# A change to a kernel

A Trainium2 kernel in Tile. Each change is traced through the code before it is run; then its result is given, and at the end why.

## The reference

~~~python
import math
import jax, jax.numpy as jnp
from jax import lax
import numpy as np
D_MODEL = 1024
BATCH = 1
SEQ = 2048
DEPTH = 1
D_CONV = D_MODEL
CONV_K = 3
D_SSM = D_MODEL
SSM_HEAD_DIM = 64
SSM_HEADS = D_SSM // SSM_HEAD_DIM
SSM_GROUPS = 2
HEADS_PER_GROUP = SSM_HEADS // SSM_GROUPS
D_STATE = 128
SSM_CONV_K = 4
CHUNK = 128
SSM_CONV_DIM = D_SSM + 2 * SSM_GROUPS * D_STATE
D_MIX = D_CONV + D_SSM
IN_COLS = 3 * D_CONV + D_SSM + SSM_CONV_DIM + SSM_HEADS
D_FF = 4 * D_MODEL
EPS = 1e-6
kernel_name = "hybrid_shortconv_ssd_parallel_groups"
def _rmsnorm(x, g):
    xf = x.astype(jnp.float32)
    y = xf * lax.rsqrt(jnp.mean(xf * xf, axis=-1, keepdims=True) + EPS)
    return (y * g.astype(jnp.float32)).astype(x.dtype)
def _causal_depthwise_conv(u, w):
    k, ch = w.shape
    return lax.conv_general_dilated(
        u, w[:, None, :].astype(u.dtype), window_strides=(1,), padding=[(k - 1, 0)],
        dimension_numbers=("NWC", "WIO", "NWC"), feature_group_count=ch)
def _ssd_chunked(x, dt, a, b, c):
    bsz, t = x.shape[:2]
    nc = t // CHUNK
    g, e, p, n = SSM_GROUPS, HEADS_PER_GROUP, SSM_HEAD_DIM, D_STATE
    xdt = (x * dt[..., None]).reshape(bsz, nc, CHUNK, g, e, p)
    adt = (dt * a).reshape(bsz, nc, CHUNK, g, e).transpose(0, 1, 3, 4, 2)
    bc = b.reshape(bsz, nc, CHUNK, g, n)
    cc = c.reshape(bsz, nc, CHUNK, g, n)
    cs = jnp.cumsum(adt, axis=-1)
    mask = jnp.tril(jnp.ones((CHUNK, CHUNK), dtype=bool))
    seg = jnp.where(mask, cs[..., :, None] - cs[..., None, :], -jnp.inf)
    decay_ls = jnp.exp(seg)
    scores = jnp.einsum("bclgn,bcsgn->bcgls", cc, bc)
    m = scores[:, :, :, None] * decay_ls
    y_diag = jnp.einsum("bcgels,bcsgep->bclgep", m, xdt)
    decay_to_end = jnp.exp(cs[..., -1:] - cs)
    states = jnp.einsum("bclgn,bcgel,bclgep->bcgepn", bc, decay_to_end, xdt)
    chunk_decay = jnp.exp(cs[..., -1])
    def step(carry, inp):
        s_c, d_c = inp
        return carry * d_c[..., None, None] + s_c, carry
    init = jnp.zeros((bsz, g, e, p, n), jnp.float32)
    _, prev = lax.scan(step, init, (jnp.moveaxis(states, 1, 0), jnp.moveaxis(chunk_decay, 1, 0)))
    prev = jnp.moveaxis(prev, 0, 1)
    y_off = jnp.einsum("bclgn,bcgepn,bcgel->bclgep", cc, prev, jnp.exp(cs))
    return (y_diag + y_off).reshape(bsz, t, SSM_HEADS, p)
def setup_inputs(seed: int = 0) -> dict:
    key = jax.random.key(seed)
    ks = jax.random.split(key, 20)
    f32 = jnp.float32
    nrm = lambda k, s, scale: jax.random.normal(k, s, f32) * scale
    gain = lambda k, s: 1.0 + 0.02 * jax.random.normal(k, s, f32)
    x = jax.random.normal(ks[0], (BATCH, SEQ, D_MODEL), f32)
    dt_min, dt_max = 1e-3, 1e-1
    u = jax.random.uniform(ks[6], (DEPTH, SSM_HEADS), f32)
    dt0 = jnp.exp(u * (math.log(dt_max) - math.log(dt_min)) + math.log(dt_min))
    dt_bias = dt0 + jnp.log(-jnp.expm1(-dt0))
    a_log = jnp.log(jax.random.uniform(ks[7], (DEPTH, SSM_HEADS), f32, 1.0, 16.0))
    return {
        "x": x,
        "norm_mix_pre": gain(ks[1], (DEPTH, D_MODEL)),
        "w_in": nrm(ks[2], (DEPTH, D_MODEL, IN_COLS), D_MODEL ** -0.5),
        "conv_a_w": nrm(ks[3], (DEPTH, CONV_K, D_CONV), CONV_K ** -0.5),
        "ssm_conv_w": nrm(ks[4], (DEPTH, SSM_CONV_K, SSM_CONV_DIM), SSM_CONV_K ** -0.5),
        "ssm_conv_b": nrm(ks[5], (DEPTH, SSM_CONV_DIM), 0.02),
        "dt_bias": dt_bias,
        "a_log": a_log,
        "d_skip": gain(ks[8], (DEPTH, SSM_HEADS)),
        "conv_out_norm": gain(ks[9], (DEPTH, D_CONV)),
        "ssm_out_norm": gain(ks[10], (DEPTH, D_SSM)),
        "w_out": nrm(ks[11], (DEPTH, D_MIX, D_MODEL), D_MIX ** -0.5),
        "norm_mix_post": gain(ks[12], (DEPTH, D_MODEL)),
        "norm_mlp_pre": gain(ks[13], (DEPTH, D_MODEL)),
        "w_up": nrm(ks[14], (DEPTH, D_MODEL, D_FF), D_MODEL ** -0.5),
        "w_down": nrm(ks[15], (DEPTH, D_FF, D_MODEL), D_FF ** -0.5),
        "norm_mlp_post": gain(ks[16], (DEPTH, D_MODEL)),
    }
def reference(x, norm_mix_pre, w_in, conv_a_w, ssm_conv_w, ssm_conv_b, dt_bias, a_log, d_skip,
              conv_out_norm, ssm_out_norm, w_out, norm_mix_post, norm_mlp_pre, w_up, w_down,
              norm_mlp_post):
    bsz, t, _ = x.shape
    split_at = [D_CONV, 2 * D_CONV, 3 * D_CONV, 3 * D_CONV + D_SSM,
                3 * D_CONV + D_SSM + SSM_CONV_DIM]
    for i in range(DEPTH):
        h = _rmsnorm(x, norm_mix_pre[i])
        proj = jnp.einsum("btd,de->bte", h, w_in[i])
        x_a, c_a, b_a, z, xbc, dt_raw = jnp.split(proj, split_at, axis=-1)
        y_a = b_a * _causal_depthwise_conv(c_a * x_a, conv_a_w[i])
        y_a = _rmsnorm(y_a, conv_out_norm[i])
        xbc = _causal_depthwise_conv(xbc, ssm_conv_w[i]) + ssm_conv_b[i].astype(xbc.dtype)
        xbc = jax.nn.silu(xbc)
        xs, bs, cs_ = jnp.split(xbc, [D_SSM, D_SSM + SSM_GROUPS * D_STATE], axis=-1)
        xs = xs.reshape(bsz, t, SSM_HEADS, SSM_HEAD_DIM).astype(jnp.float32)
        bs = bs.reshape(bsz, t, SSM_GROUPS, D_STATE).astype(jnp.float32)
        cs_ = cs_.reshape(bsz, t, SSM_GROUPS, D_STATE).astype(jnp.float32)
        dt = jax.nn.softplus(dt_raw.astype(jnp.float32) + dt_bias[i].astype(jnp.float32))
        a = -jnp.exp(a_log[i].astype(jnp.float32))
        y_s = _ssd_chunked(xs, dt, a, bs, cs_) + d_skip[i].astype(jnp.float32)[:, None] * xs
        y_s = y_s.reshape(bsz, t, D_SSM) * jax.nn.silu(z.astype(jnp.float32))
        y_s = _rmsnorm(y_s.reshape(bsz, t, SSM_GROUPS, D_SSM // SSM_GROUPS),
                       ssm_out_norm[i].reshape(SSM_GROUPS, D_SSM // SSM_GROUPS))
        y_s = y_s.reshape(bsz, t, D_SSM).astype(x.dtype)
        mix = jnp.einsum("bte,ed->btd", jnp.concatenate([y_a, y_s], axis=-1), w_out[i])
        x = x + _rmsnorm(mix, norm_mix_post[i])
        h = _rmsnorm(x, norm_mlp_pre[i])
        f = jnp.square(jax.nn.relu(jnp.einsum("btd,df->btf", h, w_up[i])))
        f = jnp.einsum("btf,fd->btd", f, w_down[i])
        x = x + _rmsnorm(f, norm_mlp_post[i])
    return x
_first_inputs = setup_inputs
def setup_inputs(seed=0):
    import zlib
    import numpy as np
    out = dict(_first_inputs(seed))
    spreads = {}
    factors = {'ssm_conv_b': 3.595,
     'd_skip': 8.0,
     'conv_out_norm': 5.491,
     'ssm_out_norm': 5.501,
     'norm_mix_post': 3.878,
     'norm_mlp_pre': 4.113,
     'norm_mlp_post': 4.954}
    for name, (base, spread) in spreads.items():
        noise = np.random.default_rng([zlib.crc32(name.encode()), seed]).standard_normal(out[name].shape)
        drawn = base * np.exp(spread * noise) if base else spread * noise
        out[name] = __import__('jax').numpy.asarray(drawn.astype(out[name].dtype))
    for name, factor in factors.items():
        out[name] = (out[name] * factor).astype(out[name].dtype)
    return out
_narrow_inputs = setup_inputs
def setup_inputs(seed=0):
    out = dict(_narrow_inputs(seed))
    wider = {'d_skip': 5.22,
     'conv_out_norm': 4.34,
     'ssm_out_norm': 4.44,
     'norm_mix_post': 3.07,
     'norm_mlp_pre': 3.43,
     'norm_mlp_post': 4.14}
    for name, times in wider.items():
        mean = out[name].mean()
        out[name] = (mean + times * (out[name] - mean)).astype(out[name].dtype)
    return out
_drawn_inputs = setup_inputs
def setup_inputs(seed=0):
    import zlib
    import numpy as np
    out = dict(_drawn_inputs(seed))
    spreads = {}
    factors = {}
    for name, (base, spread) in spreads.items():
        noise = np.random.default_rng([zlib.crc32(name.encode()), seed]).standard_normal(out[name].shape)
        drawn = base * np.exp(spread * noise) if base else spread * noise
        out[name] = __import__('jax').numpy.asarray(drawn.astype(out[name].dtype))
    for name, factor in factors.items():
        out[name] = (out[name] * factor).astype(out[name].dtype)
    return out
~~~

## The kernel

This version passes the check below. Parts that the changes do not touch are left out, as marked.

~~~python
from contextlib import ExitStack
import concourse.bass as bass
import concourse.tile as tile
from concourse import mybir
from concourse._compat import with_exitstack
from concourse.masks import make_identity
F32 = mybir.dt.float32
F32R = mybir.dt.float32r
AF = mybir.ActivationFunctionType
ALU = mybir.AluOpType
PSUM = bass.MemoryType.PSUM
DRAM = bass.MemoryType.DRAM
P = 128
T = 2048
D = 1024
KT = D // P
TB = 512
NB = T // TB
TT = TB // P
H = 16
HG = 8
HD = 64
FF = 4096
EPS = 1e-6
W = TT * H
C_GPRE, C_GMLP, C_GOUT, C_CA, C_CS, C_CB, C_DSK = 0, 8, 16, 32, 56, 104, 116
C_N = 124
C_ALL = 1536
BUFS = {
    "mm": 3, "ax": 5,
    "dtk": 1, "raw": 6, "wh": 9, "wl": 9, "hh": 8, "hl": 8, "xt": 6, "xtok": 2,
# ... lines 32 to 38 stand in the diff
                 chan, rows, hrow, out):
    nc = tc.nc
    V, S, G, PE, SY = nc.vector, nc.scalar, nc.gpsimd, nc.tensor, nc.sync
    sb = ctx.enter_context(tc.tile_pool(name="sb"))
    ps = ctx.enter_context(tc.tile_pool(name="ps", space=PSUM))
    dram = ctx.enter_context(tc.tile_pool(name="dram", bufs=1, space=DRAM))
    def big(tag, dt=F32):
        return sb.tile([P, 512], dt, tag=tag, name=tag, bufs=BUFS.get(tag, 1))
    def bank(tag="ax"):
        return ps.tile([P, 512], F32, tag=tag, name=tag, bufs=BUFS[tag])
    cst = sb.tile([P, C_ALL], F32, name="cst", bufs=1)
    used = [0]
    def cols(n, *dims):
        size = n
        for d in dims:
            size *= d
        a = cst[:, used[0]:used[0] + size]
        used[0] += size
        assert used[0] <= C_ALL
        return a.rearrange("p (a b) -> p a b", a=n) if dims else a
    ident, tri, after = cols(P), cols(P), cols(P)
    make_identity(nc, ident)
    ones, mhalf = cols(1), cols(TT)
    G.memset(ones, 1.0)
    G.memset(mhalf, -0.5)
    G.memset(tri, 1.0)
    G.affine_select(out=tri, in_=tri, pattern=[[1, P]], base=0, channel_multiplier=-1,
                    compare_op=ALU.is_ge, fill=0.0)
    G.memset(after, 1.0)
    G.affine_select(out=after, in_=after, pattern=[[-1, P]], base=-1, channel_multiplier=1,
                    compare_op=ALU.is_ge, fill=0.0)
    sel = cols(H)
    V.tensor_add(sel[:32], ident[:32, 0:H], ident[:32, H:2 * H])
    cp = cols(C_N)
    halo_a, halo_s = cols(KT, 2), cols(12, 3)
    G.memset(halo_a, 0.0)
    G.memset(halo_s, 0.0)
    x1_d = [dram.tile([P, D], F32, name=f"x1_{t}") for t in range(T // P)]
    h2_d = [dram.tile([P, KT, TB], F32, name=f"h2_{b}") for b in range(NB)]
    cs_d = [dram.tile([W, P], F32, name=f"cs{b}") for b in range(NB)]
    def split_half(src, tail=False):
        raw = big("raw")
        SY.dma_start(raw.rearrange("p (a b) -> p a b", a=src.shape[1]), src)
        hi, lo = big("twh" if tail else "wh", F32R), big("twl" if tail else "wl", F32R)
        S.copy(hi, raw)
        V.tensor_sub(lo, raw, hi.bitcast(F32))
        return hi, lo
    def split_cols(w, parts=(0, 1)):
        return [split_half(w[:, 4 * i:4 * i + 4, :]) for i in parts]
    def split_down(ff, tail=False):
        return [split_half(w_down[ff][:, j:j + 1, :], tail=tail) for j in range(2)]
    def rsqrt(dst, ss, n, tmp):
        V.tensor_scalar(tmp, ss, 1.0 / n, EPS, op0=ALU.mult, op1=ALU.add)
        G.tensor_tensor(dst, tmp, mhalf[:, :dst.shape[1]], op=ALU.pow)
    def norm_scale(halves, junk=None):
        s2, r = cols(3), cols(1)
        for i, h in enumerate(halves):
            S.activation(h if junk is None else big(junk), h, AF.Square,
                         accum_out=s2[:, i:i + 1])
        V.tensor_add(s2[:, 2:3], s2[:, 0:1], s2[:, 1:2])
        rsqrt(r, s2[:, 2:3], D, s2[:, 0:1])
        return r
    def hidden_norm(b):
        pb, rb = bank(), big("epx")
        for t in range(TT):
            tok = b * TT + t
            hs = []
            for i in range(2):
                xt = big("xtok" if b else "mix")
                SY.dma_start(xt, x[tok * P:(tok + 1) * P, i * 512:(i + 1) * 512])
                hs.append(xt)
            PE.matmul(pb[:, t * P:(t + 1) * P], lhsT=norm_scale(hs).broadcast_to([P, P]),
                      rhs=ident, start=True, stop=True)
        S.copy(rb, pb)
        return rb
    def hidden(b, rb):
        his, los = [], []
        for k in range(KT):
            xt = big("xt" if b else ("m", "row")[k % 2])
            SY.dma_start(xt, xT[:, k, b * TB:(b + 1) * TB])
            (G if b or k % 3 == 2 else V).tensor_tensor(xt, xt, rb, op=ALU.mult)
            gk = cp[:, C_GPRE + k:C_GPRE + k + 1]
            hi, lo = big("hh", F32R), big("hl", F32R)
            S.activation(hi, xt, AF.Copy, scale=gk)
            V.scalar_tensor_tensor(lo, xt, gk, hi.bitcast(F32), op0=ALU.mult, op1=ALU.subtract)
            his.append(hi)
            los.append(lo)
        return his, los
    def project(pt, w, act):
        ah, al = act
        for k in range(KT):
            wh, wl = w[k // 4]
            ks = slice((k % 4) * P, (k % 4 + 1) * P)
            PE.matmul(pt, lhsT=wh[:, ks], rhs=ah[k], start=(k == 0), stop=False)
            PE.matmul(pt, lhsT=wh[:, ks], rhs=al[k], start=False, stop=False)
            PE.matmul(pt, lhsT=wl[:, ks], rhs=ah[k], start=False, stop=(k == KT - 1))
    def out_half(k0, h, yh, yl, pts, rms=None):
        n, r = len(yh), None
        for i in range(n):
            if rms and i == n - 2:
                r = token_rms(*rms)
            wh, wl = split_half(w_out[k0 + i][:, h:h + 1, :])
            for t in range(TT):
                a, c = yh[i][:, t * P:(t + 1) * P], yl[i][:, t * P:(t + 1) * P]
                PE.matmul(pts[t], lhsT=a, rhs=wh, start=(i == 0), stop=False)
                PE.matmul(pts[t], lhsT=a, rhs=wl, start=False, stop=False)
                PE.matmul(pts[t], lhsT=c, rhs=wh, start=False, stop=(i == n - 1))
        return r
    def token_rms(sq, n):
        pt, r, tmp = bank(), cols(TT), cols(TT)
        for t in range(TT):
            PE.matmul(pt[:, t:t + 1], lhsT=sq[:, t * P:(t + 1) * P], rhs=ones,
                      start=True, stop=True)
        rsqrt(r, pt[:, :TT], n, tmp)
        return r
    def gain_split(v, i):
        g = cp[:, C_GOUT + i:C_GOUT + i + 1]
        hi, lo = big("yh", F32R), big("yl", F32R)
        S.activation(hi, v, AF.Copy, scale=g)
        V.scalar_tensor_tensor(lo, v, g, hi.bitcast(F32), op0=ALU.mult, op1=ALU.subtract)
        return hi, lo
    class Conv:
# ... lines 161 to 163 left out
        def tile(self, j, w0=None):
            if j == 0:
                self.ssacc = big("sq")
            px, pc, pb = bank("mm"), bank("mm"), bank("mm")
            for i, pt in enumerate((px, pc, pb)):
                w = w0[i] if w0 else split_cols(w_in[i * 8 + j])
                project(pt, w, self.act)
            u, v = big("u"), big("v")
            S.copy(u, px)
            V.tensor_tensor(u, pc, u, op=ALU.mult)
            w = cp[:, C_CA + 3 * j:C_CA + 3 * j + 3]
            S.activation(v, u, AF.Copy, scale=w[:, 2:3])
            for d in (1, 2):
                wd = w[:, 2 - d:3 - d]
                V.scalar_tensor_tensor(v[:, d:TB], u[:, 0:TB - d], wd, v[:, d:TB],
                                       op0=ALU.mult, op1=ALU.add)
                V.scalar_tensor_tensor(v[:, 0:d], halo_a[:, j, 2 - d:2], wd, v[:, 0:d],
                                       op0=ALU.mult, op1=ALU.add)
            V.tensor_copy(halo_a[:, j, :], u[:, TB - 2:TB])
            V.tensor_tensor(v, pb, v, op=ALU.mult)
            hi, lo = gain_split(v, j)
            self.yh.append(hi)
            self.yl.append(lo)
            if j == 0:
                S.square(self.ssacc, v)
            else:
                S.square(v, v)
                G.tensor_tensor(self.ssacc, self.ssacc, v, op=ALU.add)
        def out(self, h):
            if h == 0:
                for t in range(TT):
                    self.mix.append([big("mix") for _ in range(2)])
            pts = [bank() for _ in range(TT)]
            r = out_half(0, h, self.yh, self.yl, pts, None if h else (self.ssacc, D))
            self.ra = self.ra if h else r
            for t in range(TT):
                S.activation(self.mix[t][h], pts[t], AF.Copy, scale=self.ra[:, t:t + 1])
    carry = [None, None]
    def dt_stage(b, act):
        ah, al = act
        pt = bank("mm")
        for k in range(KT):
            wk = wdt[:, k * 32:k * 32 + P]
            PE.matmul(pt, lhsT=wk, rhs=ah[k], start=(k == 0), stop=False)
            PE.matmul(pt, lhsT=wk, rhs=al[k], start=False, stop=(k == KT - 1))
        raw = big("conv")
        S.copy(raw[:32], pt[:32])
        pd = bank()
        for c in range(TT):
            PE.matmul(pd[:, c * H:(c + 1) * H], lhsT=raw[:32, c * P:(c + 1) * P],
# ... lines 214 to 218 left out
        V.tensor_tensor(v3, pd[:, :W].rearrange("p (c h) -> p c h", h=H),
                        hb[:, 0:1, :].broadcast_to([P, TT, H]), op=ALU.add)
        V.scalar_tensor_tensor(u, v, -1.0, v, op0=ALU.mult, op1=ALU.min)
        S.activation(u, u, AF.Exp)
# ... lines 223 to 227 left out
        for n in (15, 13, 11, 9, 7, 5, 3):
            V.scalar_tensor_tensor(p, p, 1.0 / n, q, op0=ALU.add, op1=ALU.mult)
        V.scalar_tensor_tensor(p, p, 1.0, s, op0=ALU.add, op1=ALU.mult)
        V.tensor_scalar_max(v, v, 0.0)
        V.scalar_tensor_tensor(dt, p, 2.0, v, op0=ALU.mult, op1=ALU.add)
        V.tensor_tensor(adt.rearrange("p (c h) -> p c h", h=H),
                        dt.rearrange("p (c h) -> p c h", h=H),
                        abc.unsqueeze(1).broadcast_to([P, TT, H]), op=ALU.mult)
        pc = bank()
        PE.matmul(pc[:, :W], lhsT=tri, rhs=adt, start=True, stop=True)
        V.tensor_copy(cs, pc[:, :W])
        px = bank()
        PE.transpose(px[:W, :P], cs, ident)
        csT = scr[:W, 6 * W:6 * W + P]
        V.tensor_copy(csT, px[:W, :P])
        SY.dma_start(cs_d[b], csT)
        pe = bank()
        PE.matmul(pe[:, :W], lhsT=after, rhs=adt, start=True, stop=True)
        PE.matmul(pe[:, W:2 * W], lhsT=ones.broadcast_to([P, P]), rhs=adt, start=True, stop=True)
        dec = keep[:, 2 * W:4 * W]
        S.activation(dec, pe[:, :2 * W], AF.Exp)
        return dt, cs, dec.rearrange("p (a b) -> p a b", a=2)
    def conv_tile(ci, pt, tag):
        v, dst = big("conv"), big(tag)
        w = cp[:, C_CS + 4 * ci:C_CS + 4 * ci + 4]
        S.activation(v, pt, AF.Identity, scale=w[:, 3:4], bias=cp[:, C_CB + ci:C_CB + ci + 1])
        for d in (1, 2, 3):
            wd = w[:, 3 - d:4 - d]
            V.scalar_tensor_tensor(v[:, d:TB], pt[:, 0:TB - d], wd, v[:, d:TB],
                                   op0=ALU.mult, op1=ALU.add)
            V.scalar_tensor_tensor(v[:, 0:d], halo_s[:, ci, 3 - d:3], wd, v[:, 0:d],
                                   op0=ALU.mult, op1=ALU.add)
        V.tensor_copy(halo_s[:, ci, :], pt[:, TB - 3:TB])
        S.activation(dst, v, AF.Silu)
        return dst
    class Group:
        def __init__(self, b, g, act, dts, mix):
# ... lines 265 to 267 left out
            self.pre = [None] * TT
        def proj(self, wt):
            pt = bank("mm")
# ... lines 271 to 274 left out
        def btrans(self):
            pt = bank()
            for c in range(TT):
                PE.transpose(pt[:, c * P:(c + 1) * P], self.bT[:, c * P:(c + 1) * P], ident)
            self.bh, self.bl = big("bk", F32R), big("bk", F32R)
            S.copy(self.bh, pt)
# ... lines 281 to 283 left out
        def xproj(self, j):
            if j == 0:
                self.xdt = [big("xdt") for _ in range(TT)]
            self.xs.append(conv_tile(4 * self.g + j, self.proj(32 + 4 * self.g + j), "xs"))
        def xtrans(self, j):
            xs, pt = self.xs[j], bank()
            for c in range(TT):
                PE.transpose(pt[:, c * P:(c + 1) * P], xs[:, c * P:(c + 1) * P], ident)
            h0 = 8 * self.g + 2 * j
            for c in range(TT):
                V.tensor_tensor(
                    self.xdt[c][:, j * P:(j + 1) * P].rearrange("p (e d) -> p e d", e=2),
                    pt[:, c * P:(c + 1) * P].rearrange("p (e d) -> p e d", e=2),
                    self.dt[:, c * H + h0:c * H + h0 + 2].unsqueeze(2).broadcast_to([P, 2, HD]),
                    op=ALU.mult)
        def zproj(self, j):
            z = big("z")
            S.activation(z, self.proj(24 + 4 * self.g + j), AF.Silu)
            self.z.append(z)
        def prep(self, c):
            cl = slice(c * P, (c + 1) * P)
            sc = bank()
            PE.matmul(sc[:, :P], lhsT=self.bT[:, cl], rhs=self.cT[:, cl], start=True, stop=True)
# ... lines 307 to 309 left out
            V.tensor_tensor(scm, sc[:, :P], tri, op=ALU.mult)
            ms, cts = [], []
            for hf in range(2):
                h0 = 8 * self.g + 4 * hf
                row, m = big("row"), big("m")
                row3 = row.rearrange("p (h l) -> p h l", h=4)
                m3 = m.rearrange("p (h l) -> p h l", h=4)
                r0 = c * H + h0
                SY.dma_start(row, cs_d[self.b][r0:r0 + 4, :].rearrange("(o a) b -> o (a b)", o=1)
                             .broadcast_to([P, 512]))
                for e in range(4):
                    V.tensor_scalar(m3[:, e, :], row3[:, e, :], self.cs[:, r0 + e:r0 + e + 1], 0.0,
                                    op0=ALU.subtract, op1=ALU.min)
                S.activation(m, m, AF.Exp)
                if self.b or c:
                    S.activation(row, row, AF.Exp)
                    G.tensor_tensor(row3, row3, self.cT[:, cl].unsqueeze(1).broadcast_to([P, 4, P]),
                                    op=ALU.mult)
                V.tensor_tensor(m3, m3, scm.unsqueeze(1).broadcast_to([P, 4, P]), op=ALU.mult)
                ms.append(m3)
                cts.append(row3)
            self.pre[c] = ms, cts
        def core(self, c):
            b, g = self.b, self.g
            cl = slice(c * P, (c + 1) * P)
            first = b == 0 and c == 0
            last = b == NB - 1 and c == TT - 1
            old = carry[g]
            ms, cts = self.pre[c]
            xdt = self.xdt[c]
            yp = bank()
            for j in range(4):
                for e in range(2):
                    h = 2 * j + e
                    PE.matmul(yp[64 * e:64 * e + 64, j * P:(j + 1) * P],
                              lhsT=xdt[:, h * HD:(h + 1) * HD], rhs=ms[h // 4][:, h % 4, :],
                              start=True, stop=first)
                if not first:
                    for e in range(2):
                        h = 2 * j + e
                        PE.matmul(yp[64 * e:64 * e + 64, j * P:(j + 1) * P],
                                  lhsT=old[:, h * HD:(h + 1) * HD], rhs=cts[h // 4][:, h % 4, :],
                                  start=False, stop=True)
            if not last:
# ... lines 354 to 358 left out
                xd, sps, new = big("xd"), bank(), big("carry")
                G.tensor_tensor(heads(xd), heads(xdt), per_head(0), op=ALU.mult)
                xh, xl = big("xdh", F32R), big("xdl", F32R)
                S.copy(xh, xd)
                V.tensor_sub(xl, xd, xh.bitcast(F32))
                PE.matmul(sps, lhsT=self.bh[:, cl], rhs=xh, start=True, stop=False)
                PE.matmul(sps, lhsT=self.bh[:, cl], rhs=xl, start=False, stop=False)
                PE.matmul(sps, lhsT=self.bl[:, cl], rhs=xh, start=False, stop=True)
                if first:
                    V.tensor_copy(new, sps)
                else:
                    V.tensor_tensor(heads(new), heads(old), per_head(1), op=ALU.mult)
                    V.tensor_tensor(new, new, sps, op=ALU.add)
                carry[g] = new
            for j in range(4):
                V.scalar_tensor_tensor(self.xs[j][:, cl], self.xs[j][:, cl],
                                       cp[:, C_DSK + 4 * g + j:C_DSK + 4 * g + j + 1],
                                       yp[:, j * P:(j + 1) * P], op0=ALU.mult, op1=ALU.add)
        def gate(self, j):
            y = self.xs[j]
            V.tensor_tensor(y, y, self.z[j], op=ALU.mult)
            hi, lo = gain_split(y, 8 + 4 * self.g + j)
            self.yh.append(hi)
            self.yl.append(lo)
            if j == 0:
                self.sqs = big("sq")
                S.square(self.sqs, y)
            else:
                S.square(y, y)
                G.tensor_tensor(self.sqs, self.sqs, y, op=ALU.add)
        def out(self, h):
            pts = [bank() for _ in range(TT)]
            r = out_half(8 + 4 * self.g, h, self.yh, self.yl, pts, None if h else (self.sqs, 512))
            self.rs = self.rs if h else r
            for t in range(TT):
                mh = self.mix[t][h]
                V.scalar_tensor_tensor(mh, pts[t], self.rs[:, t:t + 1], mh,
                                       op0=ALU.mult, op1=ALU.add)
    def post_norm(m, tok):
        r = norm_scale(m, "eph")
        for i in range(2):
            G.tensor_tensor(m[i], m[i], gpost[i], op=ALU.mult)
            xt = big("epx")
            SY.dma_start(xt, x[tok * P:(tok + 1) * P, i * 512:(i + 1) * 512])
            V.scalar_tensor_tensor(m[i], m[i], r, xt, op0=ALU.mult, op1=ALU.add)
            S.dma_start(x1_d[tok][:, i * 512:(i + 1) * 512], m[i])
        r2 = norm_scale(m, "eph")
        for i in range(2):
            S.activation(m[i], m[i], AF.Copy, scale=r2)
    def mlp_input(m, tok):
        for i in range(2):
            pt = bank()
            for k in range(4):
                PE.transpose(pt[:, k * P:(k + 1) * P], m[i][:, k * P:(k + 1) * P], ident)
            ht = big("eph")
            S.copy(ht, pt)
            t = tok % TT
            S.dma_start(h2_d[tok // TT][:, i * 4:(i + 1) * 4, t * P:(t + 1) * P],
                        ht.rearrange("p (k t) -> p k t", k=4))
    PB = 2 * TB
    NP = FF // P // 2
# ... lines 420 to 429 stand in the diff
             ("bk", "bk", "bT", "cT", "scm", "xd", "xdh", "xdl"),
             ("xdt",) * 4 + ("conv",) * 2 + ("carry",) * 2, ("xs",) * 6 + ("u", "v"),
             ("z",) * 4 + ("xtok", "xtok", "dts", "wdt"))
# ... lines 433 to 459 stand in the diff
        eng.tensor_tensor(t1, b12, b11, op=ALU.subtract)
        eng.tensor_tensor(t2, b22, t1, op=ALU.subtract)
        eng.tensor_tensor(t3, b22, b12, op=ALU.subtract)
        eng.tensor_tensor(t4, b21, t2, op=ALU.subtract)
        return b11, b21, b22, t4, t1, t2, t3
    def hidden_sums(g, k):
        raw = {}
        for j in range(2):
            gk = cp[:, C_GMLP + 4 * j + k:C_GMLP + 4 * j + k + 1]
            for q in range(2):
# ... lines 470 to 476 stand in the diff
        out = [[None] * 4 for _ in B7]
        for i in ORDER:
            for k in range(4):
                raw = big("xt")
                SY.dma_start(raw, hs_d[g][i][k])
                out[i][k] = split(raw, home(i, k))
        return out
    gpost = [big("gain") for _ in range(2)]
    for i in range(2):
        SY.dma_start(gpost[i], rows[0:1, i * 512:(i + 1) * 512].broadcast_to([P, 512]))
    pend = []
    def drain(n):
        for _ in range(min(n, len(pend))):
            pend.pop(0)()
    rb = hidden_norm(0)
    SY.dma_start(cp, chan)
    w0 = [split_cols(w_in[8 * i], (0,)) for i in range(3)]
    act = hidden(0, rb)
    w0 = [w0[i] + split_cols(w_in[8 * i], (1,)) for i in range(3)]
    hb = cols(2, H)
    SY.dma_start(hb, hrow.broadcast_to([P, 2, H]))
    wdt = big("wdt", F32R)
    V.tensor_scalar_mul(wdt[:, KT * 32:KT * 32 + 96], ident[:, :96], 0.0)
    wraw = cols(KT, H)
    SY.dma_start(wraw, w_dt)
    w3 = wdt[:, :KT * 32].rearrange("p (k c) -> p k c", k=KT)
    V.tensor_copy(w3[:, :, 0:H], wraw)
    V.tensor_sub(w3[:, :, H:2 * H], wraw, w3[:, :, 0:H].bitcast(F32))
    abc = cols(H)
    S.activation(abc, hb[:, 1, :], AF.Exp)
    V.tensor_scalar_mul(abc, abc, -1.0)
    for b in range(NB):
        mix = []
        A = Conv(act, mix)
        A.tile(0, None if b else w0)
        drain(1)
        dts = dt_stage(b, act)
        A.tile(1)
        drain(1)
        g0 = Group(b, 0, act, dts, mix)
        g0.bproj()
        g0.cproj()
        A.tile(2)
        drain(1)
        g0.btrans()
        g0.xproj(0)
        A.tile(3)
        drain(2)
        g0.xtrans(0)
        g0.xproj(1)
        A.tile(4)
        drain(2)
        g0.xtrans(1)
        g0.xproj(2)
# ... lines 531 to 546 left out
        A.out(0)
        g0.core(2)
        g0.zproj(2)
        g0.core(3)
        g0.zproj(3)
        g1 = Group(b, 1, act, dts, mix)
        g1.bproj()
        A.out(1)
        g1.cproj()
        g1.btrans()
        for j in range(4):
            g0.gate(j)
        g1.xproj(0)
        g1.prep(0)
        g1.xproj(1)
        g1.xtrans(0)
        g1.prep(1)
        g1.xproj(2)
        g1.xtrans(1)
        if b + 1 < NB:
            rb = hidden_norm(b + 1)
        g1.xproj(3)
        g1.xtrans(2)
        g1.zproj(0)
        g1.xtrans(3)
        g1.zproj(1)
        g1.core(0)
        g1.prep(2)
        g1.core(1)
        g1.prep(3)
        g1.zproj(2)
        g1.core(2)
        g1.zproj(3)
        g1.core(3)
        for h in range(2):
            g0.out(h)
        if b + 1 < NB:
            act = hidden(b + 1, rb)
        for j in range(4):
            g1.gate(j)
        for h in range(2):
            pend.append(lambda g1=g1, h=h: g1.out(h))
        ea = [lambda mix=mix, b=b, t=t: post_norm(mix[t], b * TT + t) for t in range(TT)]
        eb = [lambda mix=mix, b=b, t=t: mlp_input(mix[t], b * TT + t) for t in range(TT)]
        pend += [ea[0], ea[1], eb[0], ea[2], eb[1], ea[3], eb[2], eb[3]]
        if b >= NB - 2:
            pend += [lambda g=b - NB + 2, k=k: hidden_sums(g, k) for k in range(4)]
    gmlp = [big("gain") for _ in range(2)]
    for i in range(2):
        S.dma_start(gmlp[i], rows[1:2, i * 512:(i + 1) * 512].broadcast_to([P, 512]))
    def up_weights(p):
        raw = {}
        for i in range(2):
            for j in range(2):
# ... lines 601 to 607 stand in the diff
            for k in range(2):
# ... lines 609 to 619 stand in the diff
            for k in range(4):
                ks = slice(k * P, (k + 1) * P)
                (wh, wl), (hh, hl) = wb7[i], hb7[i][k]
                PE.matmul(pt, lhsT=wh[:, ks], rhs=hh, start=(k == 0), stop=False)
                PE.matmul(pt, lhsT=wh[:, ks], rhs=hl, start=False, stop=False)
                PE.matmul(pt, lhsT=wl[:, ks], rhs=hh, start=False, stop=(k == 3))
            return pt
        def plus(a, pt):
# ... lines 628 to 705 stand in the diff
        for p in range(NP):
# ... lines 707 to 718 stand in the diff
    import numpy as np
    import concourse.bacc as bacc
    from concourse.bass_utils import run_bass_kernel_spmd
    def f(a):
        return np.ascontiguousarray(a)
    def cols(v):
        return np.asarray(v).reshape(-1, P).T
    x2 = np.asarray(x)[0]
    wi = np.asarray(w_in)[0]
    win_t = wi[:, :44 * P].reshape(KT, P, 44, P).transpose(2, 1, 0, 3)
    wdt_t = wi[:, 44 * P:].reshape(KT, P, H).transpose(1, 0, 2)
    wo_t = np.asarray(w_out)[0].reshape(16, P, 2, 512)
    wu_t = np.asarray(w_up)[0].reshape(KT, P, FF // P, P).transpose(2, 1, 0, 3)
    wd_t = np.asarray(w_down)[0].reshape(FF // P, P, 2, 512)
    chan = np.concatenate([
        cols(norm_mix_pre[0]), cols(norm_mlp_pre[0]), cols(conv_out_norm[0]), cols(ssm_out_norm[0]),
        np.asarray(conv_a_w)[0].reshape(3, 8, P).transpose(2, 1, 0).reshape(P, 24),
        np.asarray(ssm_conv_w)[0].reshape(4, 12, P).transpose(2, 1, 0).reshape(P, 48),
        cols(ssm_conv_b[0]), cols(np.repeat(np.asarray(d_skip)[0], HD))], axis=1)
    arrays = {
        "x": f(x2), "xT": f(x2.T.reshape(KT, P, T).transpose(1, 0, 2)), "w_in": f(win_t),
        "w_dt": f(wdt_t), "w_out": f(wo_t), "w_up": f(wu_t), "w_down": f(wd_t), "chan": f(chan),
        "rows": f(np.stack([np.asarray(norm_mix_post)[0], np.asarray(norm_mlp_post)[0]])),
        "hrow": f(np.stack([np.asarray(dt_bias)[0], np.asarray(a_log)[0]])[None]),
    }
    nc = bacc.Bacc("TRN2", target_bir_lowering=False, num_devices=1)
    aps = {k: nc.dram_tensor(k + "_dram", a.shape, mybir.dt.from_np(a.dtype),
                             kind="ExternalInput").ap() for k, a in arrays.items()}
    aps["out"] = nc.dram_tensor("out_dram", (T, D), F32, kind="ExternalOutput").ap()
    with tile.TileContext(nc, auto_bufs=True) as tc:
        hybrid_layer(tc, **aps)
    r = run_bass_kernel_spmd(nc, [{k + "_dram": a for k, a in arrays.items()}], core_ids=[0])
    return r.results[0]["out_dram"].reshape(1, T, D)
~~~

## The check

Each version is built for the chip and then run in the instruction-level simulator with its race detector on. The run must end, and the outputs must be finite and agree with the reference within bounds. A version can fail by a data race, a semaphore race, a deadlock, NaN or inf, wrong values, a read of memory that it has not written, or a refusal by the build. The simulator fills memory that was never written with NaN and refuses most reads of bytes that still belong to an earlier tile. Tile gives a tile its slot at its first write; tiles of one tag take their slots in the order in which the code first writes them, while other ready work may be reordered; a deadlock over slots is found when the kernel is built.

## Change 1, to the kernel above

~~~diff
--- before.py
+++ after.py
@@ -32,7 +32,7 @@
     "u": 1, "v": 1, "yh": 8, "yl": 8, "sq": 2,
     "conv": 2, "bk": 2, "xs": 6, "xdt": 5, "z": 4, "row": 4, "m": 4, "carry": 3,
     "mix": 8, "epx": 2, "eph": 3, "gain": 2,
-    "us": 4, "uc": 7, "acc": 30, "fx": 2,
+    "us": 4, "uc": 10, "fs": 4, "acc": 32,
 }
 @with_exitstack
 def hybrid_layer(ctx: ExitStack, tc: tile.TileContext, x, xT, w_in, w_dt, w_out, w_up, w_down,
@@ -420,10 +420,10 @@
     NG = T // PB
     B7 = range(7)
     ORDER = (0, 1, 5, 6, 4, 2, 3)
-    f_d = [[[dram.tile([P, TB], F32, name=f"f{g}_{f}_{q}") for q in range(2)]
-            for f in range(FF // P)] for g in range(NG)]
-    dn_d = [[[dram.tile([P, 512], F32, name=f"dn{p}_{i}_{s}") for s in range(2)]
-             for i in B7] for p in range(NP)]
+    f_d = [[[dram.tile([P, TB], F32, name=f"f{g}_{p}_{i}") for i in B7]
+            for p in range(NP)] for g in range(NG)]
+    dn_d = [[dram.tile([P, 512], F32, name=f"dn{p}_{i}") if i > 2 else None for i in B7]
+            for p in range(NP)]
     hs_d = [[[dram.tile([P, TB], F32, name=f"hs{g}_{i}_{k}") for k in range(4)]
              for i in B7] for g in range(NG)]
     HOMES = (("hh",) * 8, ("hl",) * 8, ("row",) * 4 + ("m",) * 4,
@@ -433,27 +433,26 @@
     def home(i, n):
         tags = HOMES[ORDER.index(i)]
         return tags[2 * n], tags[2 * n + 1]
-    def ring(i):
-        return "wh", "wl"
     def split(v, tags):
         hi, lo = (big(t, F32R) for t in tags)
         S.copy(hi, v)
         V.tensor_sub(lo, v, hi.bitcast(F32))
         return hi, lo
-    def left(a11, a12, a21, a22, tags, eng):
+    def left(a11, a12, a21, a22, eng):
+        ring = "wh", "wl"
         out = [None] * 7
-        out[0] = split(a11, tags(0))
-        out[1] = split(a12, tags(1))
+        out[0] = split(a11, ring)
+        out[1] = split(a12, ring)
         s1, s2, s3, s4 = (big("us") for _ in range(4))
         eng.tensor_tensor(s1, a21, a22, op=ALU.add)
         eng.tensor_tensor(s2, s1, a11, op=ALU.subtract)
-        out[5] = split(s2, tags(5))
+        out[5] = split(s2, ring)
         eng.tensor_tensor(s3, a11, a21, op=ALU.subtract)
-        out[6] = split(s3, tags(6))
-        out[4] = split(s1, tags(4))
+        out[6] = split(s3, ring)
+        out[4] = split(s1, ring)
         eng.tensor_tensor(s4, a12, s2, op=ALU.subtract)
-        out[2] = split(s4, tags(2))
-        out[3] = split(a22, tags(3))
+        out[2] = split(s4, ring)
+        out[3] = split(a22, ring)
         return out
     def right_sums(b11, b12, b21, b22, eng):
         t1, t2, t3, t4 = (big("us") for _ in range(4))
@@ -470,7 +469,7 @@
                 raw[j, q] = big("xt")
                 SY.dma_start(raw[j, q], h2_d[2 * g + q][:, 4 * j + k, :])
                 S.activation(raw[j, q], raw[j, q], AF.Copy, scale=gk)
-        blocks = right_sums(raw[0, 0], raw[0, 1], raw[1, 0], raw[1, 1], G)
+        blocks = right_sums(raw[0, 0], raw[0, 1], raw[1, 0], raw[1, 1], V if g else G)
         for i in ORDER:
             S.dma_start(hs_d[g][i][k], blocks[i])
     def hidden_blocks(g):
@@ -601,7 +600,7 @@
                 raw[i, j] = big("raw")
                 SY.dma_start(raw[i, j].rearrange("p (a b) -> p a b", a=4),
                              w_up[2 * p + i][:, 4 * j:4 * j + 4, :])
-        return left(raw[0, 0], raw[0, 1], raw[1, 0], raw[1, 1], ring, G)
+        return left(raw[0, 0], raw[0, 1], raw[1, 0], raw[1, 1], V)
     def down_weights(p):
         raw = {}
         for j in range(2):
@@ -609,11 +608,10 @@
                 raw[j, k] = big("raw")
                 SY.dma_start(raw[j, k].rearrange("p (a b) -> p a b", a=1),
                              w_down[2 * p + j][:, k:k + 1, :])
-        blocks = right_sums(raw[0, 0], raw[0, 1], raw[1, 0], raw[1, 1], G)
+        blocks = right_sums(raw[0, 0], raw[0, 1], raw[1, 0], raw[1, 1], V)
         for i in ORDER:
-            halves = split(blocks[i], ring(i))
-            for s in range(2):
-                SY.dma_start(dn_d[p][i][s], halves[s].bitcast(F32))
+            if i > 2:
+                SY.dma_start(dn_d[p][i], blocks[i])
     def up(g, p, hb7, wb7):
         def product(i):
             pt = bank("mm")
@@ -628,78 +626,121 @@
             c = big("uc")
             V.tensor_tensor(c, a, pt, op=ALU.add)
             return c
-        def store(c, i, q):
+        def relu2(c):
             S.activation(c, c, AF.Relu)
             S.square(c, c)
-            S.dma_start(f_d[g][2 * p + i][q], c)
+            return c
+        def save(i, c, q):
+            q.dma_start(f_d[g][p][i], c)
+        def summed(i, a, b, op):
+            c = big("fs")
+            G.tensor_tensor(c, a, b, op=op)
+            save(i, c, G)
+            return c
         s1 = big("uc")
         S.copy(s1, product(0))
-        store(plus(s1, product(1)), 0, 0)
+        a11 = relu2(plus(s1, product(1)))
+        save(0, a11, S)
         u2 = plus(s1, product(5))
         u3 = plus(u2, product(6))
         p5 = product(4)
         u4 = plus(u2, p5)
-        c22 = plus(u3, p5)
-        store(c22, 1, 1)
-        store(plus(u4, product(2)), 0, 1)
-        store(plus(u3, product(3)), 1, 0)
-    def down_load(p, m):
-        out = [None] * 7
+        a22 = relu2(plus(u3, p5))
+        save(3, a22, S)
+        a21 = relu2(plus(u4, product(2)))
+        t1 = summed(4, a21, a22, ALU.add)
+        t2 = summed(5, t1, a11, ALU.subtract)
+        summed(6, a11, a21, ALU.subtract)
+        a12 = relu2(plus(u3, product(3)))
+        save(1, a12, S)
+        summed(2, a12, t2, ALU.subtract)
+    LATE = 6
+    ROUND = (("hh",), ("hl",)), (("row",) * 4 + ("m",) * 4, ("xdt",) * 4 + ("z",) * 4)
+    step = [0]
+    def down_operands(i, p):
+        n = step[0]
+        step[0] += 1
+        raw = big("raw")
+        if i > 2:
+            SY.dma_start(raw, dn_d[p][i])
+        else:
+            SY.dma_start(raw.rearrange("p (a b) -> p a b", a=1),
+                         w_down[2 * p + (i > 0)][:, i // 2:i // 2 + 1, :])
+        w = split(raw, ("wh", "wl"))
+        f = []
+        for g in range(NG):
+            raw = big("xt")
+            SY.dma_start(raw, f_d[g][p][i])
+            f.append(split(raw, [r[n % len(r)] for r in ROUND[g]]))
+        return f, w
+    def half(m, s2, tok, i, eng):
+        S.activation(big("us"), m, AF.Square, accum_out=s2[:, i:i + 1])
+        eng.tensor_tensor(m, m, gmlp[i], op=ALU.mult)
+    def finish(m, s2, tok):
+        r = cols(1)
+        V.tensor_add(s2[:, 2:3], s2[:, 0:1], s2[:, 1:2])
+        rsqrt(r, s2[:, 2:3], D, s2[:, 0:1])
+        for i in range(2):
+            xt = big("uc")
+            SY.dma_start(xt, x1_d[tok][:, i * 512:(i + 1) * 512])
+            V.scalar_tensor_tensor(xt, m[i], r, xt, op0=ALU.mult, op1=ALU.add)
+            (SY, S)[i].dma_start(out[tok * P:(tok + 1) * P, i * 512:(i + 1) * 512], xt)
+    def down_stage():
+        sites = [(g, t) for g in range(NG) for t in range(TT)]
+        u, w, c, s2 = {}, {}, {}, {}
+        def add(dst, a, pt):
+            dst = big("acc") if dst is None else dst
+            V.tensor_tensor(dst, a, pt, op=ALU.add)
+            return dst
+        def close(i, k, pt):
+            g, t = k
+            tok = 2 * g * TT + t
+            if i == 0:
+                u[k] = big("acc")
+                S.copy(u[k], pt)
+            elif i == 1:
+                c[k] = add(None, u[k], pt)
+                s2[k] = cols(3)
+                half(c[k], s2[k], tok, 0, G)
+            elif i == 5:
+                add(u[k], u[k], pt)
+            elif i == 6:
+                w[k] = add(None, u[k], pt)
+            elif i == 4:
+                u[k] = add(u[k], u[k], pt), add(None, w[k], pt)
+            elif i == 2:
+                add(u[k][0], u[k][0], pt)
+                half(u[k][0], s2[k], tok, 1, V)
+                finish([c[k], u[k][0]], s2[k], tok)
+                s2[k] = cols(3)
+                half(u[k][1], s2[k], tok + TT, 1, G)
+            else:
+                add(w[k], w[k], pt)
+                half(w[k], s2[k], tok + TT, 0, V)
+                finish([w[k], u[k][1]], s2[k], tok + TT)
         for i in ORDER:
-            hi, lo = (big(t, F32R) for t in home(i, 2 + m))
-            SY.dma_start(hi.bitcast(F32), dn_d[p][i][0])
-            SY.dma_start(lo.bitcast(F32), dn_d[p][i][1])
-            out[i] = hi, lo
-        return out
-    def f_load(g, p, m):
-        raw = {}
-        for q in range(2):
-            for j in range(2):
-                raw[q, j] = big("raw")
-                SY.dma_start(raw[q, j], f_d[g][2 * p + j][q])
-        return left(raw[0, 0], raw[0, 1], raw[1, 0], raw[1, 1], lambda i: home(i, m), G)
-    def down(ps_, g, acc, last):
-        first = ps_[0] == 0
-        fb = [f_load(g, p, m) for m, p in enumerate(ps_)]
-        wb = [down_load(p, m) for m, p in enumerate(ps_)]
-        todo = [(i, t) for i in ORDER for t in range(TT)]
-        if last and g == NG - 1:
-            todo.sort(key=lambda it: it[1])
-        for n, (i, t) in enumerate(todo):
-            ts = slice(t * P, (t + 1) * P)
-            pt = bank(("ax", "mm")[n % 2])
-            for m in range(len(ps_)):
-                (fh, fl), (wh, wl) = fb[m][i], wb[m][i]
-                PE.matmul(pt, lhsT=fh[:, ts], rhs=wh, start=(m == 0), stop=False)
-                PE.matmul(pt, lhsT=fh[:, ts], rhs=wl, start=False, stop=False)
-                PE.matmul(pt, lhsT=fl[:, ts], rhs=wh, start=False, stop=(m == len(ps_) - 1))
-            if first:
-                acc[i, t] = big("acc")
-                S.copy(acc[i, t], pt)
-            else:
-                V.tensor_tensor(acc[i, t], acc[i, t], pt, op=ALU.add)
-            if last and i == ORDER[-1]:
-                combine(g, acc, t)
-    def combine(g, acc, t):
-        p1, p2, p3, p4, p5, p6, p7 = (acc[i, t] for i in B7)
-        G.tensor_tensor(p2, p1, p2, op=ALU.add)
-        V.tensor_tensor(p6, p1, p6, op=ALU.add)
-        V.tensor_tensor(p7, p6, p7, op=ALU.add)
-        G.tensor_tensor(p6, p6, p5, op=ALU.add)
-        V.tensor_tensor(p5, p7, p5, op=ALU.add)
-        V.tensor_tensor(p4, p7, p4, op=ALU.add)
-        G.tensor_tensor(p3, p6, p3, op=ALU.add)
-        tok = 2 * g * TT + t
-        finish([p2, p3], tok)
-        finish([p4, p5], tok + TT)
-    def finish(m, tok):
-        r = norm_scale(m, "fx")
-        for i in range(2):
-            (G, V)[i].tensor_tensor(m[i], m[i], gmlp[i], op=ALU.mult)
-            xt = big("fx")
-            SY.dma_start(xt, x1_d[tok][:, i * 512:(i + 1) * 512])
-            V.scalar_tensor_tensor(m[i], m[i], r, xt, op0=ALU.mult, op1=ALU.add)
-            S.dma_start(out[tok * P:(tok + 1) * P, i * 512:(i + 1) * 512], m[i])
+            late = LATE if i == ORDER[-1] else 0
+            banks = {k: bank("mm" if n < 3 else "ax") for n, k in enumerate(sites)}
+            def mac(p, ops, k):
+                (fh, fl), (wh, wl) = ops[0][k[0]], ops[1]
+                ts = slice(k[1] * P, (k[1] + 1) * P)
+                PE.matmul(banks[k], lhsT=fh[:, ts], rhs=wh, start=(p == 0), stop=False)
+                PE.matmul(banks[k], lhsT=fh[:, ts], rhs=wl, start=False, stop=False)
+                PE.matmul(banks[k], lhsT=fl[:, ts], rhs=wh, start=False, stop=(p == NP - 1))
+            kept = []
+            for p in range(NP):
+                ops = down_operands(i, p)
+                if p >= NP - late:
+                    kept.append((p, ops))
+                    continue
+                for k in sites:
+                    mac(p, ops, k)
+                    if p == NP - 1:
+                        close(i, k, banks[k])
+            for k in sites if kept else ():
+                for p, ops in kept:
+                    mac(p, ops, k)
+                close(i, k, banks[k])
     ahead = list(range(NP))
     for g in range(NG):
         hb7 = hidden_blocks(g)
@@ -707,12 +748,9 @@
             wb7 = up_weights(p)
             up(g, p, hb7, wb7)
             drain(1)
-            if 2 < p < NP - 2 and p % 3 != 2:
+            if p in ((3, 5, 7, 9, 11, 13, 15), (3, 4, 6, 7, 8, 10, 11, 12, 14))[g]:
                 down_weights(ahead.pop(0))
-    for g in range(NG):
-        acc = {}
-        for p in range(0, NP, 2):
-            down((p, p + 1), g, acc, p + 2 == NP)
+    down_stage()
 def kernel(x, norm_mix_pre, w_in, conv_a_w, ssm_conv_w, ssm_conv_b, dt_bias, a_log, d_skip,
            conv_out_norm, ssm_out_norm, w_out, norm_mix_post, norm_mlp_pre, w_up, w_down,
            norm_mlp_post):
~~~

### Trace

1. Hunks in diff order.
- `BUFS`: `uc` 7 to 10, new `fs` 4, `acc` 30 to 32, `fx` dropped.
- `f_d` becomes `[g][p][i]`, seven blocks per pair. `dn_d` becomes `[p][i]`, with `None` for `i <= 2`.
- `ring(i)` removed; `left` loses `tags` and always splits into `wh`/`wl`.
- `hidden_sums` uses `V` for `g` 1; `up_weights` and `down_weights` use `V`.
- `down_weights` stores four unsplit blocks.
- `up` stores the seven left operands of the down product (tags `uc`, `fs`).
- `down_load`, `f_load`, `down` and `combine` give way to `down_operands`, `half`, `finish` and `down_stage`, with eight banks open at once.
- The `down_weights` schedule and the final call change.

2. Names. Does anything still call a removed name? `left` is called only from `up_weights`, with five arguments. `home` remains for `hidden_blocks`. `fx` has no user left. `gmlp` is assigned before `down_stage()` runs. In `finish`, `out` is the kernel's parameter, since neither `finish` nor `down_stage` binds that name. `for k in sites if kept else ()` parses as a conditional iterable. Closed.

3. Which block is which in `up`? The left operand is indexed by (ff tile `i`, K half `j`), the right by (K half, token block `q`). The removed stores give the mapping: `plus(u4, product(2))` was ff 0, q 1, and `plus(u3, product(3))` was ff 1, q 0. The removed `f_load` passed `raw[q, j]`, so for the down product a21 is (q 1, ff 0) and a12 is (q 0, ff 1). The new code names `a21 = relu2(plus(u4, product(2)))` and `a12 = relu2(plus(u3, product(3)))`. Both agree.

4. Sums against `left`: slot 4 is a21+a22, which is `t1`. Slot 5 is s1-a11, which is `t2`. Slot 6 is a11-a21. Slot 2 is a12-s2, written by `summed(2, a12, t2, ALU.subtract)`. Slots 0, 1 and 3 are a11, a12 and a22. All seven of `f_d[g][p]` are saved, for every `p` and both `g`.

5. Does anything overwrite an operand still being read? `relu2` works in place on `c`, a fresh tile from `plus`, so `u3` survives for `a12`. After `relu2` only DMAs and `G` sums read the tile. `G.tensor_tensor` takes SBUF operands only, as the Trainium skill requires of GpSimd. `G.dma_start(f_d[g][p][i], c)` is a plain same-dtype SBUF-to-DRAM copy, and Tile supplies its waits.

6. `uc` slots in `up`. First writes are s1, a11, u2, u3, u4, a22, a21, a12: eight per trip against 10 slots. The next trip's third one reuses s1's slot, and s1's last read is `u2`. `fs` has four per trip against four slots: the next `t1` waits for the old `t1`'s save and for `t2`, both issued earlier. No later tile is needed to free an earlier one. `mm`: `p5` stays through `u4` and `a22`, with two other slots. Closed.

7. Are all `dn_d` entries written before reading? `g` 0 gives 7 values of `p` and `g` 1 gives 9, so `ahead` is popped 16 times and `NP` is 4096/128/2 = 16. Blocks 3 to 6 are written for each. The reads, under `if i > 2`, touch only those.

8. `i <= 2` reads `w_down[2 * p + (i > 0)][:, i // 2:i // 2 + 1, :]`. Trip i = 0: tile 2p, half 0, b11. i = 1: tile 2p+1, half 0, b21. i = 2: tile 2p+1, half 1, b22. `right_sums` returns `b11, b21, b22, t4, t1, t2, t3`, so the indices agree. The source shape [128, 1, 512] matches the rearranged `raw`.

9. Recombination in `close`, order 0, 1, 5, 6, 4, 2, 3. u = P0; c = P0+P1; u = P0+P5; w = u+P6; u becomes (u+P4, w+P4); u[0] += P2; w += P3. The removed `combine` had p2 = p1+p2, p3 = p6+p5+p3, p4 = p7+p4, p5 = p7+p5 in its one-based names: the same four outputs. `finish([p2, p3], tok)` and `finish([p4, p5], tok + TT)` correspond to `[c, u[0]]` and `[w, u[1]]`.

10. Is `w[k]` still intact at i = 3? At i = 4 `add(None, w[k], pt)` writes a new tile, so it is. Is u[1] scaled before anything else needs it? `half` for u[1] runs at i = 2, after its last add at i = 4.

11. Sum of squares. `half` writes column `i` of `s2`, then multiplies by `gmlp[i]`; the square reads the ungained value first, ordered by Tile's write-after-read tracking. For `tok`, columns 0 and 1 are filled at i = 1 and i = 2, then `finish`. A new `cols(3)` replaces `s2[k]`; column 1 is filled at i = 2 and column 0 at i = 3. Every column is written before `V.tensor_add` reads it. Does `cols` overflow 1536? Sixteen tokens take 3 + 1 each, exactly what the removed calls to `norm_scale` took.

12. `acc`: u 8, c 8, w 8, second u 8, total 32 alive through i = 4, against 32 slots. Would one more be asked for? The adds at i = 5, 2 and 3 are in place, so none is. It fits exactly.

13. PSUM. Sites 0 to 2 take `mm` (3), sites 3 to 7 take `ax` (5): eight banks. The skill's PSUM page says two open groups may not both clear in the same bank × quadrant; here each group has its own bank, with start at p 0 and stop at p 15. Next `i`: each bank is reused after `close` has read it. Each `V` add has one PSUM input, which is legal.

14. Late part, i = 3: `p >= 10` is kept, six operand sets. `n` is 106 to 111, modulo 8 equal to 2 to 7: two `row`, four `m`, two `xdt`, four `z`, against 4, 4, 5, 4 slots. `hh`, `hl` need 6 of 8; `wh`, `wl` 6 of 9. The `row` tiles of n = 104 and 105 belong to p = 8 and 9, already consumed. `raw` and `xt` are freed by `split`. Per site, p runs 10 to 15 and then `close`; no site needs a slot held by a later site. No cycle.

15. Entry to the down stage: `hh`, `row`, `xdt` and `z` still hold `hb7` of `g` 1. Their last readers are the matmuls of `up(1, 15)`, which do not depend on anything in `down_stage`. In `mac` the ff tile is stationary, 128 columns per `ts`, with `wh` moving at 512, the same roles as in the removed `down`.

16. Space. New slots are +3, +4, +2 and -2 of 2 KiB, net 14 KiB. The printed `BUFS` counts already exceed a partition before the change (about 330 KiB), so `auto_bufs=True` must share or shrink space by a rule that is not printed. The total cannot be formed; some risk stays open.

17. Weighing. No data race, unwritten read or algebra fault was found. The riskiest new access is the fourth set of `acc` tiles, closed by `"acc": 32` and the in-place adds, followed by the six kept operand sets, closed by the counts in step 14. What remains is the builder's treatment of space. The forecast is a pass.

Verdict before the run: it passes the check (chance of passing: 77 in 100).

### Result

The version passed the check.

## Why change 1 passed

A near version produced NaN or inf:

~~~text
NonfiniteError: dn15_5_387 has 65536 nan elements, 100%
~~~

From that version to this one:

~~~diff
--- before.py
+++ after.py
@@ -749,5 +749,5 @@
             up(g, p, hb7, wb7)
             drain(1)
-            if (3 <= p <= 13 and p % 2 == 1 - g) or (g and p in (3, 7, 11, 14)):
+            if p in ((3, 5, 7, 9, 11, 13, 15), (3, 4, 6, 7, 8, 10, 11, 12, 14))[g]:
                 down_weights(ahead.pop(0))
     down_stage()
~~~

The easiest place to break was the count of `down_weights(ahead.pop(0))` calls. `ahead` holds 16 pairs, since `NP` is 16, and each call writes blocks 3 to 6 of one `dn_d[p]`. `down_operands` later reads `dn_d[p][i]` for every `p` and every `i > 2`. So the schedule must fire exactly 16 times over the two passes of `g`. The new tuples give 7 for `g` 0 and 9 for `g` 1, which makes 16. The removed test `2 < p < NP - 2 and p % 3 != 2` gave 8 in each pass.

The near version fell one short. For `g` 0 its test takes 3, 5, 7, 9, 11, 13: six. For `g` 1 it takes 4, 6, 8, 10, 12 plus 3, 7, 11, 14: nine. With fifteen pops, pair 15 stayed in `ahead` and its blocks were never stored.

The message fits: `dn15_5` is pair 15, block 5, the first block above 2 in `ORDER`, and 65536 elements is 128 by 512, the whole tile. The rule comes from the check: memory that was never written holds NaN. The only differing line is the schedule; 15 was added to the `g` 0 list.

On a chip. No chip run of this version is shown, and a pass in the simulator leaves that open.

The trace in hindsight. Step 7 decided it: it counted 7 and 9 against `NP` of 16 and matched the blocks written with those read. The near run confirms that this count carries the result.

Step 16 is false in "The printed `BUFS` counts already exceed a partition before the change (about 330 KiB)": 330 KiB is all 165 listed slots, and eight of them (`mm`, `ax`) are PSUM banks. The SBUF entries are 157 slots of 2 KiB, or 314 KiB, still above a partition.

Step 16 also left space open, because the sharing rule under `auto_bufs=True` is not printed; the pass settles that this version fits. It agrees too with the `acc` total of 32 in step 12 and the six kept operand sets in step 14.

To carry over. When a work list is drained by a hand-written schedule inside another loop, count the iterations that fire over all outer passes and compare the sum with the list's length and with the range the consumer reads.
